# A change to a kernel

A Trainium2 kernel in raw Bass. Each change is traced through the code before it is run; then its result is given, and at the end why.

## The inputs

From the reference program:

~~~python
D_MODEL = 2048
BATCH = 1
SEQ = 256
DEPTH = 1
HEAD_DIM = 128
N_ATTN_HEADS = 8
ATTN_WIDTH = N_ATTN_HEADS * HEAD_DIM
N_CONV_GROUPS = 8
CONV_CH = N_CONV_GROUPS * HEAD_DIM
MIX_WIDTH = ATTN_WIDTH + CONV_CH
IN_COLS = 3 * ATTN_WIDTH + 2 * CONV_CH
CONV_K = 31
MOBA_BLOCK = 256
MOBA_TOPK = 3
Q_CHUNK = 128
D_FF = -(-8 * D_MODEL // (3 * 256)) * 256
N_MOD = 6
RMS_EPS = 1e-6
LN_EPS = 1e-5
NEG_INF = -1e30
CTX_LEN = 256
GRID_W = 64
N_MIXERS = 3
MIXER_NA = 0
MIXER_GMLP = 1
MIXER_CONV = 2
NA_HEADS = 16
HEAD_DIM_2 = D_MODEL // NA_HEADS
WIN_H = 8
WIN_W = 16
QROWS = 2
GM_WIDTH = 2 * D_MODEL
GM_GROUPS = 16
GM_GROUP_DIM = GM_WIDTH // GM_GROUPS
GM_CHUNK = 128
FFN_DIM = 5504
EPS = 1e-6
_drawn_inputs = setup_inputs
def setup_inputs(seed=0):
    out = dict(first_inputs(seed))
    for name, value in second_inputs(seed + 1).items():
        if name != "x":
            out[name + "_2"] = value
    return out
def setup_inputs(seed=0):
    import zlib
    import numpy as np
    out = dict(_drawn_inputs(seed))
    spreads = {}
    factors = {'mix_pre_g': 8.0,
     'mix_post_g': 8.0,
     'conv_b': 5.942,
     'conv_ln_g': 8.0,
     'conv_ln_b': 8.0,
     'ffn_pre_g': 7.252,
     'ffn_post_g': 8.0,
     'norm_mix_g_2': 8.0,
     'b_ada_2': 3.362,
     'na_q_g_2': 8.0,
     'na_k_g_2': 8.0,
     'na_rpb_2': 8.0,
     'ffn_conv_b_2': 42.974,
     'norm_ffn_g_2': 8.0}
    for name, (base, spread) in spreads.items():
        noise = np.random.default_rng([zlib.crc32(name.encode()), seed]).standard_normal(out[name].shape)
        drawn = base * np.exp(spread * noise) if base else spread * noise
        out[name] = __import__('jax').numpy.asarray(drawn.astype(out[name].dtype))
    for name, factor in factors.items():
        out[name] = (out[name] * factor).astype(out[name].dtype)
    return out
~~~

## The kernel

This version passes the check below. Parts that the changes do not touch are left out, as marked.

~~~python
from contextlib import ExitStack
import concourse.bass as bass
from concourse import mybir
F32 = mybir.dt.float32
F32R = mybir.dt.float32r
ALU = mybir.AluOpType
ACT = mybir.ActivationFunctionType
AX = mybir.AxisListType.X
P = 128
D = 2048
KD = D // P
SEQ = 256
NT = SEQ // P
HD = 128
C = 512
# ... lines 16 to 20 left out
TAPS = 31
# ... lines 22 to 26 left out
GRID = 64
# ... lines 28 to 35 left out
T_AG = 0
# ... lines 37 to 46 left out
def program(nc, ins, out):
    ctx = ExitStack()
    with ctx:
        names = [0]
        base = -(-nc.sbuf_base // 64) * 64
        def at(name, shape, offset, dt=F32):
            return nc.alloc_sbuf_tensor_at(name, shape, dt, offset=base + offset)
        KB = 1024
# ... lines 55 to 67 left out
        acc0 = at("acc0", [P, D], 112 * KB)
        acc1 = at("acc1", [P, D], 120 * KB)
# ... lines 70 to 73 left out
        u_pad = at("u_pad", [P, H1, PADT], 144 * KB)
        causal = at("causal", [P, NT, SEQ], 154 * KB)
        cvec = at("cvec", [P, 24 + H1 * TAPS], 156 * KB)
# ... lines 77 to 83 stand in the diff
        k_t = at("k_t", [P, GH, 2 * SEQ], E + 4 * KB)
        v_n = at("v_n", [P, 2 * NT, C], E + 12 * KB)
        p_t = at("p_t", [P, 2, C], E + 20 * KB)
        bias_t = at("bias_t", [P, 2, SEQ], E + 24 * KB)
        diag = at("diag", [P, 4, P], E + 24 * KB)
        ctx_n = [at("ctx_n0", [P, D], E + 8 * KB), at("ctx_n1", [P, D], E - 4 * KB)]
# ... lines 90 to 119 left out
        ada_rows = at("ada_rows", [P, C], E + 22 * KB)
        sums = at("sums", [P, C], E + 24 * KB)
        last_hi = at("last_hi", [P, RING, TILE], 128 * KB, F32R)
        last_lo = at("last_lo", [P, RING, TILE], 144 * KB, F32R)
        last_f_hi = at("last_f_hi", [P, RING, SEQ], 160 * KB, F32R)
# ... lines 125 to 142 stand in the diff
        sel = at("sel", [P, 32], S0 + 5760)
        folded = at("folded", [P, 2, D // 32], E + 25 * KB)
        folded_2 = at("folded_2", [P, 2, D // 32], S0 + 5184)
        assert base + S0 + 5888 <= nc.sbuf_usable_end
        ps = ctx.enter_context(nc.psum_tensor("ps", [P, 8, C], F32))
# ... lines 148 to 150 left out
        TABLE_ROWS = H2 * DR // TABLE_PARTS
# ... lines 152 to 154 left out
        def sem(name):
            return ctx.enter_context(nc.semaphore(name))
# ... lines 157 to 169 left out
        sel_ready = sem("sel_ready")
        fold_ready = sem("fold_ready")
        rows_landed = sem("rows_landed")
        norm_landed = sem("norm_landed")
        xt_done = sem("xt_done")
        xt_used = sem("xt_used")
        hf_ready = sem("hf_ready")
# ... lines 177 to 183 stand in the diff
        post_landed = sem("post_landed")
        out_landed = sem("out_landed")
        const_ready = sem("const_ready")
        pool_step = sem("pool_step")
# ... lines 188 to 196 left out
        hlo_ready = sem("hlo_ready")
# ... lines 198 to 287 left out
        EIGHTHS = 8
        EC = D // EIGHTHS
        START_TILES = 3 * CT
        START_GROUPS = 4 * EIGHTHS
# ... lines 292 to 309 left out
        def _(sp):
            def tile_cols(T, j, w, j2, col, width=C):
# ... lines 312 to 314 left out
                sp.wait_ge(lo_ready, T + j + 1)
                sp.dma_start(dst, src).then_inc(raw_landed[s], 16)
            def tile_rows(T, j, w, row, half):
                s = j % RING
                src = w[bass.ds(row, P), half * TILE:(half + 1) * TILE]
                sp.wait_ge(lo_ready, T + j + 1)
                sp.dma_start(raw[:, s, :], src).then_inc(raw_landed[s], 16)
            def tile_in(n, chunk, j):
                s = n % RING
                sp.wait_ge(lo_ready, n + 1)
                sp.dma_start(raw[:, s, :], ins["w_in_tiles"][chunk * CT + j]).then_inc(raw_landed[s], 16)
            def unit(w, sec, n, row, half):
                src = w[bass.ds(row, P), sec * D + half * TILE:sec * D + (half + 1) * TILE]
                sp.wait_ge(ada_used, n + 1)
                sp.dma_start(ada[:, half, :], src).then_inc(ada_landed[half], 16)
# ... lines 330 to 336 left out
            def mixer_tile(n):
                if n < START_TILES:
                    tile_in(n, ag_chunk(*((0, 0), (0, 1), (1, 0))[n % 3]), n // 3)
                elif n < T_QKV1:
                    tile_in(n, ag_chunk(1, 1), n - START_TILES)
                elif n < T_OUT1:
                    i, j = (n - T_QKV1) // (3 * CT), (n - T_QKV1) % (3 * CT)
# ... lines 344 to 350 stand in the diff
                sp.dma_start(slots[slot_of(g)][:, :, :], ins["ada_first"][g]).then_inc(first_landed[slot_of(g)], 16)
            for g in range(4):
# ... lines 353 to 359 stand in the diff
                first_group(4 * e + 2)
                first_group(4 * e + 3)
                mixer_tile(3 * e + 1)
                mixer_tile(3 * e + 2)
            for n in range(START_TILES, T_FF1):
                mixer_tile(n)
# ... lines 366 to 472 left out
            def out_part(t, c0, width):
                cs = slice(c0, c0 + width)
                sp.dma_start(out[0, t * P:(t + 1) * P, cs], x[:, t, cs]).then_inc(out_landed, 16)
            for t in (1, 0):
                sp.wait_ge(x_half, 2 * PH_DOWN2 + 2 - t)
                out_part(t, 0, TILE)
            for t in (1, 0):
                sp.wait_ge(x_part, NT + 2 - t)
                out_part(t, TILE, C)
                sp.wait_ge(x_ready, 2 * PH_DOWN2 + 2 - t)
                out_part(t, TILE + C, C)
            sp.wait_ge(out_landed, 16 * 3 * NT)
        @block.gpsimd
        def _(pool):
            steps = [0]
            def link(ins_):
# ... lines 489 to 509 stand in the diff
            for c in range(4):
                link(pool.memset(pick_c[32 * c:32 * c + 1, :, c:c + 1], 1.0))
            pool.sem_inc(const_ready, 1)
            link(pool.memset(causal[:, :, :], 0.0))
            pool.affine_select(out=causal[:, :, :], in_=causal[:, :, :], compare_op=ALU.is_ge, fill=NEG, base=0,
                               pattern=[[P, NT], [-1, SEQ]], channel_multiplier=1).then_inc(const_ready, 1)
            def group(g):
                slot, (sec, k) = slot_of(g), rows_of(g)
                src = ins["ada_w"][0][k * P:(k + 1) * P, sec * D:(sec + 1) * D].rearrange("p (r n) -> p r n", r=4)
                if slot == 4 and g < START_GROUPS + 3:
                    pool.wait_ge(hlo_ready, EIGHTHS)
                elif g < START_GROUPS + 3:
                    pool.wait_ge(group_done, START_GROUPS - 4 + slot + 1)
                else:
                    pool.wait_ge(group_done, g - 2)
                pool.dma_start(slots[slot][:, :, :], src).then_inc(slot_landed[slot], 16)
            pool.memset(u_pad[:, :, 0:TAPS - 1], 0.0).then_inc(const_ready, 1)
# ... lines 527 to 535 left out
            gates = [0]
            def broadcast_gate(row):
                for c in range(4):
# ... lines 539 to 549 stand in the diff
                if g in range(40, 48):
                    table_heads(2 * (g - 40))
                if g == 58:
                    pool.wait_ge(table_landed, 16 * H2)
                    link(pool.tensor_scalar(tab[:, :], tab[:, :], 1.0 / SCALE, None, ALU.mult))
            pool.wait_ge(acc_clear, 1)
            pool.dma_start(acc_s[0:1, :], ins["ada_b"][0:1, 4 * D:5 * D]).then_inc(scale_bias, 16)
            for k in range(KD):
                src = ins["ada_w"][0][k * P:(k + 1) * P, 4 * D:5 * D].rearrange("p (c n) -> p c n", c=2)
# ... lines 559 to 563 left out
            def bias_row(n, which, b, sec):
                acc = (acc0, acc1, tmp)[which]
                pool.wait_ge(acc_clear, n)
                pool.dma_start(acc[0:1, :], ins[b][0:1, sec * D:(sec + 1) * D]).then_inc(acc_bias[which], 16)
            pool.dma_start(qg[:, :], ins["na_q_g_2"][0:1, :].to_broadcast([P, HD])).then_inc(norm_landed, 16)
            pool.dma_start(kg[:, :], ins["na_k_g_2"][0:1, :].to_broadcast([P, HD])).then_inc(norm_landed, 16)
# ... lines 570 to 578 left out
            W, WH = 16, 8
# ... lines 580 to 584 left out
            for n, tile in enumerate(MASK_AFTER):
# ... lines 586 to 590 left out
                link(pool.affine_select(out=v, in_=v, compare_op=ALU.is_ge, fill=NEG, base=WH,
                                        pattern=[[0, TABLE_ROWS], [1, GRID - W]], channel_multiplier=-1))
                v = skew_s[:, rows, W:GRID]
                link(pool.affine_select(out=v, in_=v, compare_op=ALU.is_gt, fill=NEG, base=WH - W,
                                        pattern=[[0, TABLE_ROWS], [-1, GRID - W]], channel_multiplier=1))
# ... lines 596 to 605 left out
            pool.wait_ge(hlo_ready, 36)
# ... lines 607 to 624 left out
        def _(act):
            steps = [0]
            def link(ins_):
                steps[0] += 1
                ins_.then_inc(act_step, 1)
                act.wait_ge(act_step, steps[0])
            def hi(T, j, sooner=0):
                s = j % RING
                act.wait_ge(raw_landed[s], T * (16 // RING) + 16 * (j // RING + 1))
                act.wait_ge(tile_used, T + (j + 1 - sooner))
                act.activation(w_hi[:, s, :], raw[:, s, :], ACT.Copy).then_inc(hi_ready, 1)
            def last_tile_hi(T, j):
                s = j % RING
                act.wait_ge(raw_landed[s], T * (16 // RING) + 16 * (j // RING + 1))
# ... lines 639 to 646 stand in the diff
            def std_of(ss, n):
                act.wait_ge(ss_ready, ss + 1)
                act.activation(stat[:, 36 + n % 4:37 + n % 4], stat[:, 32 + n % 4:33 + n % 4], ACT.Sqrt,
                               scale=1.0 / D, bias=eps_rms[:, :]).then_inc(std_ready, 1)
# ... lines 651 to 655 left out
            def modulated(n0, m_, s_, order, idx):
# ... lines 657 to 659 left out
                if n >= 2:
                    act.wait_ge(hlo_ready, n - 1)
                for k in range(nk):
                    s = act.activation(h_f[:, s_ % 2, k * w:(k + 1) * w], ps[:, 6 + b, k * w:(k + 1) * w], ACT.Identity,
                                       scale=cols[:, idx, k0 + k:k0 + k + 1], bias=cols[:, idx + 1, k0 + k:k0 + k + 1])
                s.then_inc(tr_free[b], 1)
            def ctx_modulated(e):
                for b in range(2):
                    act.wait_ge(tr_done[b], M["ctx"] + e + 1)
                    act.wait_ge(hlo_ready, 28 + 2 * e + b - 1)
                    for k in range(2):
                        kk = 4 * e + 2 * b + k
# ... lines 672 to 679 stand in the diff
            act.wait_ge(x_landed, 16)
            squares(x[:, 1, :], 0)
            std_of(0, 0)
            act.wait_ge(row_squared, 1)
            act.sem_inc(ss_ready, 1)
            std_of(1, 1)
            def evacuate_sums(e):
                b, m_ = sums_bank(e)
                act.wait_ge(group_done, 4 * e + 4)
                act.activation(sums[:, :], ps[:, 6 + b, :], ACT.Copy).then_inc(tr_free[b], 1)
            def start_hi(e):
                b, m_ = sums_bank(e)
                act.wait_ge(tr_free[b], m_ + 2)
                for k in range(2 * e, 2 * e + 2):
# ... lines 694 to 707 stand in the diff
                for last, b, dst in ((SH2_FIRST[-1], 1, sums), (SH2_LAST[-1], 1, sums)):
                    if n == tile_before(last) + RING + 1:
                        act.wait_ge(group_done, last + 1)
                        act.activation(dst[:, :], ps[:, 6 + b, :], ACT.Copy).then_inc(tr_free[b], 1)
                hi(T_AG, n)
            for n in range(START_TILES, START_TILES + 3):
                mixer_hi(n)
            def sigmoid_of_g(tiles):
                chunk_wait(T_AG, tiles)
# ... lines 717 to 720 left out
            def conv_products(times):
                for _ in range(times):
# ... lines 723 to 730 left out
                    for c in range(c0, c1):
                        dst, src, wv = conv_operands(c, tap)
                        if tap == 0:
                            s = act.activation(dst, src, ACT.Identity, scale=wv, bias=cvec[:, c:c + 1])
                        else:
# ... lines 736 to 742 stand in the diff
                    for r in range(4):
                        act.dma_start(post1[32 * r:32 * r + 32, :],
                                      ins["mix_post_g"][0:1, r * C:(r + 1) * C].to_broadcast([32, C])).then_inc(post_landed, 16)
# ... lines 746 to 788 left out
            def half_stats(norm, phase, ts=(1, 0)):
                if norm is None:
                    return
                for t in ts:
                    if norm:
                        y = ps[:, 4 * t:4 * t + 2, :].rearrange("p b n -> p (b n)")
                        link(act.activation(junk_h[:, :], y, ACT.Square, accum_out=stat[:, 44 + t:45 + t]))
                        act.activation(stat[:, 46 + t:47 + t], stat[:, 44 + t:45 + t], ACT.Identity,
                                       scale=1.0 / D, bias=eps_rms[:, :]).then_inc(half_squares, 1)
# ... lines 798 to 811 left out
            def y_stat(n, phase, t, Tend):
                y_first(phase, t, 1, Tend)
                act.activation(stat[:, 36 + n % 4:37 + n % 4], stat[:, 48 + t:49 + t], ACT.Sqrt,
                               scale=1.0 / D, bias=stat[:, 56 + t:57 + t]).then_inc(std_ready, 1)
# ... lines 816 to 1159 left out
        def _(dve):
            steps = [0]
            def link(ins_, off=0):
                steps[0] += 1
                ins_.then_inc(dve_step, 1)
                dve.wait_ge(dve_step, off + steps[0])
            def lo(T, j):
                s = j % RING
                dve.wait_ge(hi_ready, T + (j + 1))
                dve.tensor_tensor(w_lo[:, s, :], raw[:, s, :], w_hi[:, s, :].bitcast(F32), ALU.subtract).then_inc(lo_ready, 1)
# ... lines 1170 to 1173 left out
            def unit(n, k, half, vec, acc, then_ctx=None):
                dve.wait_ge(ada_landed[half], n * 8 + (16 - 8 * half - 40 * UNITS))
                dve.wait_ge(ada_used, n + 1)
                a = acc[:, half * TILE:(half + 1) * TILE]
                ins_ = dve.scalar_tensor_tensor(out=a, in0=ada[:, half, :], scalar=cact[:, bass.ds(k + vec * KD, 1)],
                                                in1=a, op0=ALU.mult, op1=ALU.add)
                if then_ctx is not None:
                    a2 = then_ctx[:, half * TILE:(half + 1) * TILE]
                    ins_ = dve.scalar_tensor_tensor(out=a2, in0=ada[:, half, :], scalar=cact[:, bass.ds(k + 2 * KD, 1)],
# ... lines 1183 to 1201 left out
            def shift_cols(M_, *idxs):
                for b in range(2):
                    dve.wait_ge(tr_done[b], M_ + 1)
                for b, (idx, c, k0, k1) in enumerate(halves_of(idxs)):
                    dve.tensor_copy(cols[:, idx, k0:k1], ps[:, 6, c:c + k1 - k0]).then_inc(tr_free[b], 1)
            def scale_cols(M_, g, *idxs, bank=6):
                for b in range(2):
                    dve.wait_ge(tr_done[b], M_ + 1)
                for b, (idx, c, k0, k1) in enumerate(halves_of(idxs)):
                    dve.scalar_tensor_tensor(out=cols[:, idx, k0:k1], in0=ps[:, bank, c:c + k1 - k0], scalar=1.0,
                                             in1=vecs[:, g + k0:g + k1], op0=ALU.add, op1=ALU.mult).then_inc(tr_free[b], 1)
            def read_row(n, post=None):
                dve.wait_ge(row_summed, n)
                if post is not None:
                    ins_ = dve.tensor_tensor(gate_row[:, :], ps[:, 6, :], post[:, :], ALU.mult)
# ... lines 1217 to 1224 left out
            def make_diag(n, slot):
                r = rows_rstd(n)
                dve.tensor_scalar(diag[:, slot, :], ident[:, :], r, None, ALU.mult).then_inc(xn_ready, 1)
            def split(n, b, m_, at_, f, hi_, lo_):
# ... lines 1229 to 1231 left out
                dve.tensor_tensor(lo_[at_], f, hi_[at_].bitcast(F32), ALU.subtract).then_inc(hlo_ready, 1)
# ... lines 1233 to 1236 left out
                      h_f[:, s_ % 2, 0:nk * w].rearrange("p (k n) -> p k n", k=nk), h_hi, h_lo)
            def split_ctx(e):
                for b in range(2):
# ... lines 1240 to 1250 stand in the diff
            make_diag(1, 0)
            dve.wait_ge(rstd_spread, 1)
            dve.tensor_copy(rstd_bc[:, :], ps[:, 7, 0:SEQ]).then_inc(rstd_read, 1)
            dve.wait_ge(rstd_read, 1)
            for n in range(8):
                e, t = n // 2, 1 - n % 2
                dve.wait_ge(xt_done, n + 1)
                dve.tensor_tensor(xn_t[:, 4 * e:4 * e + 4, t * P:(t + 1) * P],
                                  ps[:, n % 6, :].rearrange("p (k n) -> p k n", k=4),
                                  rstd_bc[:, t * P:(t + 1) * P].unsqueeze(1).to_broadcast([P, 4, P]), ALU.mult)\
                    .then_inc(xt_used, 1)
            dve.wait_ge(xt_used, 8)
# ... lines 1263 to 1272 left out
            def first_gate():
                dve.wait_ge(post_landed, 64)
                dve.wait_ge(group_done, G1_ALL[-1] + 1)
                dve.tensor_tensor(ada_rows[:, :], ps[:, 6, :], post1[:, :], ALU.mult).then_inc(tr_free[0], 1)
# ... lines 1277 to 1280 left out
            def start_lo(e):
                b, m_ = sums_bank(e)
                dve.wait_ge(tr_free[b], m_ + 2)
                if e >= 2:
                    dve.wait_ge(hlo_ready, e - 1)
                for k in range(2 * e, 2 * e + 2):
                    dve.tensor_scalar(h_f0[:, k % 4, :], xn_t[:, k, :], cols[:, 0, k:k + 1], cols[:, 1, k:k + 1],
# ... lines 1288 to 1290 left out
                dve.wait_ge(hf_ready, 2 * e + 2)
                dve.wait_ge(hhi_ready, e + 1)
# ... lines 1293 to 1304 stand in the diff
                if n == tile_before(G1_ALL[-1]) + RING + 2:
                    first_gate()
                if n == tile_before(SH2_LAST[-1]) + RING + 2:
                    second_shift()
                lo(T_AG, n)
# ... lines 1310 to 1322 left out
            def softmax(U, Mb, nkt, bias, landed, beside, tight=False):
# ... lines 1324 to 1345 left out
                for u in range(PER_GROUP):
# ... lines 1347 to 1350 left out
                    link(dve.reciprocal(stat[:, 6 + b:7 + b], stat[:, 4 + b:5 + b]), off[0])
# ... lines 1352 to 1354 left out
                        beside(u)
                    elif u + 1 < PER_GROUP:
# ... lines 1357 to 1363 stand in the diff
                for _ in range(times):
                    if taps_done[1] == len(CONV_ROUNDS):
# ... lines 1366 to 1874 left out
        def _(pe):
# ... lines 1876 to 1884 left out
            def chunk_tile(T, j0, j, targets, width=C, early=False, ts=range(NT), ready=None, o_free=None):
                s = (j0 + j) % RING
                pe.wait_ge(lo_ready, T + (j0 + j + 1 + RING))
                for (hi_, lo_, pair, use) in targets:
# ... lines 1889 to 1894 left out
                    for kk in range(2):
# ... lines 1896 to 1898 left out
                        for t in ts:
# ... lines 1900 to 1903 left out
                            mm = pe.matmul(o, lo_[:, k, a], wh, start=False, stop=(k == KD - 1))
# ... lines 1905 to 1920 left out
            def columns_tile(T, j0, j, pair, use, width=C, between=iter(())):
# ... lines 1922 to 1925 left out
                for kk in range(2):
                    k = 2 * j + kk
                    for g in range(width // P):
# ... lines 1929 to 1934 left out
                        mm = pe.matmul(o, w_lo[:, s, a], h_hi[:, k, :], start=False,
# ... lines 1936 to 1938 left out
            def wide_tile(T, j0, j, part, use, width=C, ts=BOTH, banks_free=lambda g: None, halfway=lambda: None):
# ... lines 1940 to 1943 left out
                for kk in range(2):
# ... lines 1945 to 1947 left out
                    for g in range(width // P):
# ... lines 1949 to 1953 left out
                        mm = pe.matmul(ps[:, 4 * part + g, n], w_lo[:, s, a], h_hi[:, k, n], start=False,
# ... lines 1955 to 1962 left out
            def to_columns(src, m_, groups=GH):
                for b in range(2):
                    bank_free(b, m_)
                    for g in range(2 * b, min(2 * b + 2, groups)):
                        for t in range(NT):
                            mm = pe.transpose(ps[:, 6 + b, (g % 2 * NT + t) * P:(g % 2 * NT + t + 1) * P],
                                              src[:, t, g * P:(g + 1) * P], ident[:, :])
                    mm.then_inc(tr_done[b], 1)
            def folded_columns(n, folds, m_, bank=6, of=folded):
# ... lines 1972 to 1974 left out
                for r in range(4):
                    mm = pe.matmul(ps[32 * r:32 * r + 32, bank, 0:n * KD], sel[:, :],
# ... lines 1977 to 1980 left out
            def sum_row(acc, bank):
                for c in range(4):
                    mm = pe.matmul(ps[32 * c:32 * c + 1, bank, :], ones[:, 0:1], acc[:, c * C:(c + 1) * C],
                                   start=True, stop=True)
                mm.then_inc(row_summed, 1)
            def rows(m_, s_, order, xn):
# ... lines 1987 to 1989 left out
                for k in range(nk):
                    kk = k0 + k
                    for o, t in enumerate(ts):
                        mm = pe.matmul(ps[:, 6 + b, (k * len(ts) + o) * P:(k * len(ts) + o + 1) * P],
                                       x[:, t, kk * P:(kk + 1) * P], diag[:, t, :], start=True, stop=True)
                mm.then_inc(tr_done[b], 1)
            def boundary(T, m_, xn, n0):
                def more(s_):
                    rows(m_, s_, ROWS_WIDE, xn)
                def tile(j, ts, halfway=lambda: None):
                    pe.wait_ge(hlo_ready, n0 + rows_done(ROWS_WIDE, j, ts))
# ... lines 2001 to 2017 left out
            def turn_tile(T, target, n0, j, ts):
                pe.wait_ge(hlo_ready, n0 + rows_done(ROWS_TURN, j, ts))
# ... lines 2020 to 2044 left out
            def down_turn(T, target, m_, xn, n0, between, beside):
# ... lines 2046 to 2067 left out
                beside(0)
                for j in range(5, CT):
                    tile(j, BOTH)
# ... lines 2071 to 2092 stand in the diff
                    yield
# ... lines 2094 to 2100 stand in the diff
            def rows_group(g):
                slot, (sec, k) = slot_of(g), rows_of(g)
                b = int(sec == 3)
                if g == G1_ALL[0]:
                    pe.wait_ge(tr_free[b], M["a_g1"])
                    for c in range(4):
                        pe.matmul(ps[32 * c:32 * c + 1, 6 + b, :], pick_c[:, 0, c:c + 1], ada_rows[:, :], start=True, stop=False)
                if g == SH2_FIRST[0]:
                    pe.wait_ge(tr_free[b], M["a_g1"])
                    pe.matmul(ps[:, 6 + b, :], ident[:, :], ada_rows[:, :], start=True, stop=False)
# ... lines 2111 to 2115 left out
                for r in range(4):
                    mm = pe.matmul(ps[32 * r:32 * r + 1, 6 + b, :], cact[:, k:k + 1], slots[slot][:, r, :],
                                   start=False, stop=last)
                    if last and r == 2:
                        mm.then_inc(tr_done[b], 1)
                mm.then_inc(group_done, 1)
            def pick_shift():
                pe.wait_ge(tr_free[1], M["a_sh2"] + 1)
                bank_free(0, M["a_sh2"])
                for k in range(4):
                    mm = pe.matmul(ps[:, 6, 4 * k:4 * k + 4], sums[:, k * P:(k + 1) * P], pick_c[:, 1, :],
                                   start=True, stop=True)
                mm.then_inc(tr_done[0], 1)
# ... lines 2129 to 2134 stand in the diff
                        mm = pe.transpose(ps[:, n % 6, k * P:(k + 1) * P], x[:, t, (4 * e + k) * P:(4 * e + k + 1) * P],
                                          ident[:, :])
                    mm.then_inc(xt_done, 1)
            def start_tile(n, between=iter(())):
                j = n // 3
                if n % 3 == 0:
                    pe.wait_ge(hlo_ready, j + 1)
                columns_tile(T_AG, n - j, j, n % 3, 0, between=between)
# ... lines 2143 to 2173 stand in the diff
                for g in range(START_GROUPS, GROUPS):
                    if tile_before(g) == n:
                        rows_group(g)
            def mixer_columns(n0, pair, use):
                for n in range(n0, n0 + CT):
                    columns_tile(T_AG, n0, n - n0, pair, use)
# ... lines 2180 to 2184 left out
            def attention(U, Mb, nkt, first, beside, tight=False, v_there=lambda: None):
# ... lines 2186 to 2190 left out
                def values(u):
# ... lines 2192 to 2196 left out
                    for k in range(key_tiles(u, nkt)):
                        o = ps[:, 3 if tight else 2 + u % 2, 0:P]
                        mm = pe.matmul(o, (v_1 if nkt == NT else v_n)[:, k, u // 2 * HD:(u // 2 + 1) * HD],
                                       (p_1 if nkt == NT else p_t)[:, u % 2, k * P:(k + 1) * P], start=(k == 0), stop=(k == key_tiles(u, nkt) - 1))
                    mm.then_inc(o_done, 1)
# ... lines 2202 to 2209 left out
                for u in range(PER_GROUP):
# ... lines 2211 to 2222 left out
                    for k in range(key_tiles(u, nkt)):
                        mm = pe.transpose(ps[:, 6 + u % 2, k * P:(k + 1) * P], prob_of(u, nkt)[:, k * P:(k + 1) * P],
                                          ident[:, :])
                    mm.then_inc(tr_done[u % 2], 1)
# ... lines 2227 to 2257 left out
            def row_product(wh, wl, fh, fl, half, first, last, ts, hold=None, cs=range(2)):
                for t in ts:
# ... lines 2260 to 2262 left out
                    for c in cs:
# ... lines 2264 to 2266 left out
                        mm = pe.matmul(o, fl[:, a], wh[:, c * C:(c + 1) * C], start=False, stop=last)
                return mm
            def last_rows(T, n, operands, beside=lambda step: None):
                steps_ = [*(((j,), (0, 1)) for j in range(n - 2)), ((n - 2, n - 1), (0,)), ((n - 2, n - 1), (1,))]
                for t in (1, 0):
                    for step, (js, cs) in enumerate(steps_):
                        for j in js:
# ... lines 2274 to 2277 left out
                            mm = row_product(wh, wl, fh, fl, 1, False, j == n - 1, (t,), cs=cs)
# ... lines 2279 to 2323 left out
            def columns_of_u(i, bank):
                pe.wait_ge(pair_free[1], i + (USE1["up1"] + 2))
                for g in range(GH):
                    for t in range(NT):
                        mm = pe.transpose(ps[:, bank + g // 2, (g % 2 * NT + t) * P:(g % 2 * NT + t + 1) * P],
# ... lines 2329 to 2407 left out
            def ctx_rows(e):
                pe.wait_ge(ctx_scaled, NT)
                for b in range(2):
                    bank_free(b, M["ctx"] + e)
                    for k in range(2):
                        kk = 4 * e + 2 * b + k
                        for t in range(NT):
                            mm = pe.transpose(ps[:, 6 + b, (k * NT + t) * P:(k * NT + t + 1) * P],
                                              ctx_n[t][:, kk * P:(kk + 1) * P], ident[:, :])
                    mm.then_inc(tr_done[b], 1)
# ... lines 2418 to 2470 left out
            wide_chunk(T, CT, 0, i + USE0["gate2"] + 1, TAILC)
            wide_chunk(T + 2 * CT, 0, 1, i + 1 + USE1["up2"], TAILC)
# ... lines 2473 to 2479 stand in the diff
def kernel(**inputs):
    import numpy as np
# ... lines 2482 to 2484 left out
    arrays, ins = {}, {}
    ada_w, w_in = np.asarray(inputs["ada_w"])[0], np.asarray(inputs["w_in"])[0]
    first = ada_w[:, :2 * D].reshape(2, 8, P, 2, 8, D // 8)
    def columns(*names):
        return np.concatenate([np.asarray(inputs[k]).reshape(-1, P).T for k in names], axis=1)
    conv_w = np.asarray(inputs["conv_w"])[0].reshape(TAPS, H1, P).transpose(2, 1, 0).reshape(P, H1 * TAPS)
# ... lines 2491 to 2499 stand in the diff
    for name in _INS:
        a = laid.get(name)
        if a is None:
            a = np.ascontiguousarray(inputs[name])
        arrays[f"in_{name}"] = a
        ins[name] = nc.dram_tensor(f"in_{name}", a.shape, mybir.dt.from_np(a.dtype), kind="ExternalInput").ap()
    out = nc.dram_tensor("out", (1, SEQ, D), F32, kind="ExternalOutput").ap()
    program(nc, ins, out)
    r = run_bass_kernel_spmd(nc, [arrays], core_ids=[0])
    return r.results[0]["out"]
~~~

## The check

Each version is built for the chip and then run in the instruction-level simulator with its race detector on. The run must end, and the outputs must be finite and agree with the reference within bounds. A version can fail by a data race, a semaphore race, a deadlock, NaN or inf, wrong values, a read of memory that it has not written, or a refusal by the build. The simulator fills memory that was never written with NaN and refuses most reads of bytes that still belong to an earlier tile. The race detector takes semaphore waits and drains, with what follows from them, as order. Queue order serves between TensorE's matmuls and transposes, except in the row-tile case below; on another engine it does not order a compute instruction's write after an earlier compute instruction's read, whatever the distance. It also counts as data races, when nothing orders them, two engines on one PSUM bank and 32-partition quadrant, reads included; two matmuls from different row tiles of one tiling mode into one bank and quadrant; and two Pool instructions in which different Q7 cores both read or both write the same 16 partitions, the cores being counted from each operand's start partition. A wait on an engine's compute instruction covers its earlier compute instructions. Most reads of SBUF or PSUM bytes last written under another tensor's name are refused, padding included.

## Change 1, to the kernel above

~~~diff
--- before.py
+++ after.py
@@ -77,7 +77,6 @@
         mean1 = at("mean1", [P, P], 158 * KB)
         rstd_ln = at("rstd_ln", [P, SEQ], 159 * KB)
         rstd_bc = at("rstd_bc", [P, SEQ], 196 * KB)
-        bias_c = at("bias_c", [P, 2, KD], 197 * KB)
         taps = at("taps", [P, 2, 4, SEQ], 168 * KB)
         E = 176 * KB
         q_t = at("q_t", [P, GH, SEQ], E)
@@ -125,18 +124,17 @@
         last_f_lo = at("last_f_lo", [P, RING, SEQ], 164 * KB, F32R)
         skew_s = at("skew_s", [GRID, H2 * DR, GRID], 148 * KB)
         S0 = 202 * KB
-        ident = at("ident", [P, P], S0)
-        ones = at("ones", [P, P], S0 + 512)
-        vecs = at("vecs", [P, 112], S0 + 1024)
-        cact = at("cact", [P, 48], S0 + 1472)
-        fcw = at("fcw", [P, 4, 86], S0 + 1664)
-        qg = at("qg", [P, HD], S0 + 3040)
-        kg = at("kg", [P, HD], S0 + 3552)
-        cols = at("cols", [P, 10, KD], S0 + 4064)
-        stat = at("stat", [P, 64], S0 + 4704)
-        eps_rms = at("eps_rms", [P, 1], S0 + 4960)
-        eps_ln = at("eps_ln", [P, 1], S0 + 4992)
-        pick = at("pick", [P, 32], S0 + 5024)
+        consts = at("consts", [P, 401], S0)
+        ident, ones, vecs = consts[:, 0:128], consts[:, 128:256], consts[:, 256:368]
+        bias_c, pick_1 = consts[:, 368:400].rearrange("p (a k) -> p a k", a=2), consts[:, 400:401]
+        cact = at("cact", [P, 48], S0 + 1632)
+        fcw = at("fcw", [P, 4, 86], S0 + 1824)
+        qg = at("qg", [P, HD], S0 + 3200)
+        kg = at("kg", [P, HD], S0 + 3712)
+        cols = at("cols", [P, 10, KD], S0 + 4224)
+        stat = at("stat", [P, 64], S0 + 4864)
+        eps_rms = at("eps_rms", [P, 1], S0 + 5120)
+        eps_ln = at("eps_ln", [P, 1], S0 + 5152)
         tab = at("tab", [DR * H2, LANES], S0 + 5184)
         pick_c = at("pick_c", [P, 2, 4], S0 + 5696)
         zero = at("zero", [P, 1], S0 + 5728)
@@ -177,7 +175,8 @@
         ada_used = sem("ada_used")
         acc_clear = sem("acc_clear")
         acc_bias = [sem(f"acc_bias{i}") for i in range(3)]
-        vec_landed = sem("vec_landed")
+        consts_landed = sem("consts_landed")
+        banks_clear = sem("banks_clear")
         small_landed = sem("small_landed")
         x_landed = sem("x_landed")
         ctx_landed = sem("ctx_landed")
@@ -344,7 +343,8 @@
                     tile_in(n, 2 * (j // CT) + i, j % CT)
                 else:
                     out_tile(T_OUT1, n - T_OUT1, w_out1, ORDER1)
-            sp.dma_start(x[:, :, :], ins["x"][0].rearrange("(t p) d -> p t d", p=P)).then_inc(x_landed, 16)
+            for t in (1, 0):
+                sp.dma_start(x[:, t, :], ins["x"][0, t * P:(t + 1) * P, :]).then_inc(x_landed, 16)
             def first_group(g):
                 if g >= 4:
                     sp.wait_ge(group_done, g - 3)
@@ -353,7 +353,13 @@
                 first_group(g)
             for n in range(3):
                 mixer_tile(n)
-            for e in range(1, EIGHTHS):
+                if n < 2:
+                    first_group(4 + n)
+            first_group(6)
+            first_group(7)
+            for n in range(3, 6):
+                mixer_tile(n)
+            for e in range(2, EIGHTHS):
                 first_group(4 * e)
                 first_group(4 * e + 1)
                 mixer_tile(3 * e)
@@ -489,21 +495,12 @@
                 steps[0] += 1
                 ins_.then_inc(pool_step, 1)
                 pool.wait_ge(pool_step, steps[0])
-            link(pool.memset(ident[:, :], 0.0))
             pool.memset(eps_rms[:, :], RMS_EPS)
             pool.memset(eps_ln[:, :], LN_EPS)
-            pool.memset(zero[:, :], 0.0)
-            pool.memset(ones[:, :], 1.0).then_inc(const_ready, 1)
-            pool.affine_select(out=ident[:, :], in_=ident[:, :], compare_op=ALU.not_equal, fill=1.0, base=0,
-                               pattern=[[-1, P]], channel_multiplier=1).then_inc(const_ready, 1)
+            pool.memset(zero[:, :], 0.0).then_inc(const_ready, 1)
             pool.memset(mean1[:, :], 1.0 / (H1 * HD)).then_inc(const_ready, 1)
             link(pool.memset(ada_rows[:, :], 0.0))
             pool.dma_start(ada_rows[4:28, :], ins["ada_b"].rearrange("a (r n) -> (a r) n", n=C)).then_inc(rows_landed, 16)
-            link(pool.memset(pick[:, :], 0.0))
-            link(pool.affine_select(out=pick[:, :], in_=pick[:, :], compare_op=ALU.not_equal, fill=1.0, base=-4,
-                                    pattern=[[-1, 32]], channel_multiplier=1))
-            for r in range(4):
-                link(pool.memset(pick[32 * r:32 * r + 1, :], 1.0))
             link(pool.memset(pick_c[:, :, :], 0.0))
             link(pool.affine_select(out=pick_c[:, :, :], in_=pick_c[:, :, :], compare_op=ALU.not_equal, fill=1.0, base=-12,
                                     pattern=[[-4, 2], [-1, 4]], channel_multiplier=1))
@@ -539,11 +536,11 @@
                     gates[0] += 1
                     pool.partition_broadcast(acc0[:, c * C:(c + 1) * C], row[32 * c:32 * c + 1, :]).then_inc(gate_ready, 1)
                     pool.wait_ge(gate_ready, gates[0])
-            pool.wait_ge(hlo_ready, EIGHTHS)
-            pool.dma_start(cvec[:, :], ins["conv_columns"]).then_inc(small_landed, 16)
-            pool.dma_start(fcw[:, :, :], ins["ffn_conv_columns"]).then_inc(small_landed, 16)
             for g in range(START_GROUPS, GROUPS):
                 group(g)
+                if g == START_GROUPS + 1:
+                    pool.dma_start(cvec[:, :], ins["conv_columns"]).then_inc(small_landed, 16)
+                    pool.dma_start(fcw[:, :, :], ins["ffn_conv_columns"]).then_inc(small_landed, 16)
                 if g == G1_ALL[-1] + 3:
                     pool.wait_ge(tr_free[0], M["a_g1"] + 1)
                     broadcast_gate(ada_rows)
@@ -639,8 +636,7 @@
                 act.activation(last_hi[:, s, :], raw[:, s, :], ACT.Copy).then_inc(hi_ready, 1)
             def chunk_wait(T, j):
                 act.wait_ge(tile_used, T + (j + RING))
-            act.dma_start(vecs[:, :], ins["vector_columns"]).then_inc(vec_landed, 16)
-            act.dma_start(bias_c[:, :, :], ins["first_bias_columns"]).then_inc(vec_landed, 16)
+            act.dma_start(consts[:, :], ins["constants"]).then_inc(consts_landed, 16)
             act.wait_ge(const_ready, 1)
             def squares(src, n):
                 act.activation(junk[:, :], src, ACT.Square, accum_out=stat[:, 32 + n % 4:33 + n % 4]).then_inc(ss_ready, 1)
@@ -672,8 +668,8 @@
                         s = act.activation(h_f[:, b, k * SEQ:(k + 1) * SEQ], ps[:, 6 + b, k * SEQ:(k + 1) * SEQ], ACT.Identity,
                                            scale=cols[:, 6, kk:kk + 1], bias=cols[:, 7, kk:kk + 1])
                     s.then_inc(tr_free[b], 1)
-            act.activation(stat[:, 60:61], ones[:, 0:1], ACT.Silu)
-            act.wait_ge(vec_landed, 32)
+            act.activation(stat[:, 60:61], zero[:, :], ACT.Silu)
+            act.wait_ge(consts_landed, 16)
             act.activation(cact[:, :], vecs[:, 0:48], ACT.Silu).then_inc(cact_ready, 1)
             link(act.activation(stat[:, 63:64], ones[:, 0:1], ACT.Copy))
             act.activation(stat[:, 60:61], stat[:, 63:64], ACT.Sqrt)
@@ -694,14 +690,17 @@
                     s = act.activation(h_hi[:, k, :], xn_t[:, k, :], ACT.Identity,
                                        scale=cols[:, 0, k:k + 1], bias=cols[:, 1, k:k + 1])
                 s.then_inc(hhi_ready, 1)
-            act.wait_ge(xt_used, 8)
             for e in range(EIGHTHS):
-                if e:
+                if e >= 2:
                     hi(T_AG, 3 * e)
                 evacuate_sums(e)
+                if e == 0:
+                    act.wait_ge(xt_used, 2)
+                elif e % 2 == 0:
+                    act.wait_ge(xt_used, e + 2)
                 start_hi(e)
-                if e == 0:
-                    hi(T_AG, 0)
+                if e < 2:
+                    hi(T_AG, 3 * e)
                 hi(T_AG, 3 * e + 1)
                 hi(T_AG, 3 * e + 2)
             def mixer_hi(n):
@@ -736,7 +735,7 @@
                             s = act.activation(taps[:, a % 2, c - c0, :], src, ACT.Copy, scale=wv)
                     s.then_inc(conv_prod, 1)
             sigmoid_of_g(START_TILES)
-            act.wait_ge(const_ready, 6)
+            act.wait_ge(const_ready, 5)
             act.wait_ge(small_landed, 32)
             for n in range(CT):
                 if n == 4:
@@ -1240,11 +1239,11 @@
                     k = 4 * e + 2 * b
                     split(28 + 2 * e + b, b, M["ctx"] + e + 1, (slice(None), slice(k, k + 2), slice(0, SEQ)),
                           h_f[:, b, :].rearrange("p (k n) -> p k n", k=2), hc_hi, hc_lo)
-            dve.wait_ge(const_ready, 2)
+            dve.memset(ps[:, 6:8, :], 0.0).then_inc(banks_clear, 1)
+            dve.wait_ge(consts_landed, 16)
             dve.tensor_reduce(sel[:, :], ident[:, :].rearrange("p (a j) -> p j a", j=32), AX, ALU.add).then_inc(sel_ready, 1)
-            dve.wait_ge(vec_landed, 32)
             link(dve.tensor_scalar(bias_c[:, 1, :], bias_c[:, 1, :], 1.0, None, ALU.add))
-            dve.wait_ge(x_landed, 16)
+            dve.wait_ge(x_landed, 32)
             dve.tensor_tensor_reduce(tmp[:, :], x[:, 0, :], x[:, 0, :], 1.0, 0.0, ALU.mult, ALU.add, stat[:, 33:34])\
                 .then_inc(row_squared, 1)
             make_diag(0, 1)
@@ -1293,12 +1292,12 @@
                 dve.tensor_tensor(h_lo[:, k, :], h_f0[:, f:f + 2, :], h_hi[:, k, :].bitcast(F32),
                                   ALU.subtract).then_inc(hlo_ready, 1)
             for e in range(EIGHTHS):
-                if e:
+                if e >= 2:
                     lo(T_AG, 3 * e)
                 first_cols(e)
                 start_lo(e)
-                if e == 0:
-                    lo(T_AG, 0)
+                if e < 2:
+                    lo(T_AG, 3 * e)
                 lo(T_AG, 3 * e + 1)
                 lo(T_AG, 3 * e + 2)
             def mixer_lo(n):
@@ -1357,7 +1356,7 @@
                         max_of(u + 1)
                         beside(u + 1)
             off = [0]
-            dve.wait_ge(const_ready, 6)
+            dve.wait_ge(const_ready, 5)
             dve.wait_ge(small_landed, 32)
             taps_done = [0, 0, 0]
             def conv_sums(times):
@@ -2071,22 +2070,20 @@
                     beside(j - RING)
             lat = (h_hi, h_lo)
             con = (hc_hi, hc_lo)
-            pe.wait_ge(const_ready, 2)
+            pe.wait_ge(consts_landed, 16)
             def group(g):
                 e, sec, half = g // 4, g // 2 % 2, g % 2
                 slot = slot_of(g)
                 b, m_ = sums_bank(e)
                 if g % 4 == 0 and e >= 2:
                     pe.wait_ge(tr_free[b], m_)
-                if g % 4 == 0 and e < 2:
-                    pe.matmul(ps[:, 6 + b, :], ident[:, :], ada_rows[:, :], start=True, stop=False)
                 pe.wait_ge(first_landed[slot], 16 * slot_uses(g))
                 for r in range(8):
                     k = 8 * half + r
                     c = 32 * (r % 4)
                     mm = pe.matmul(ps[c:c + 1, 6 + b, sec * EC:(sec + 1) * EC], cact[:, k:k + 1],
                                    slots[slot][:, r // 2, r % 2 * EC:(r % 2 + 1) * EC],
-                                   start=(e >= 2 and g % 4 == 0 and r < 4), stop=(sec == 1 and half == 1 and r >= 4))
+                                   start=(g % 4 == 0 and r < 4), stop=(sec == 1 and half == 1 and r >= 4))
                 mm.then_inc(group_done, 1)
             def pick_columns(e, after=0):
                 for _ in range(after):
@@ -2094,7 +2091,7 @@
                 b, m_ = sums_bank(e)
                 pe.wait_ge(tr_free[b], m_ + 1)
                 for o in range(4):
-                    mm = pe.matmul(ps[:, 6 + b, o:o + 1], sums[:, o * P:(o + 1) * P], pick[:, 28:29], start=True, stop=True)
+                    mm = pe.matmul(ps[:, 6 + b, o:o + 1], sums[:, o * P:(o + 1) * P], pick_1[:, :], start=True, stop=True)
                     if o == 3:
                         mm.then_inc(tr_done[b], 2)
                     yield
@@ -2129,6 +2126,8 @@
             def x_columns(n0, n1):
                 for n in range(n0, n1):
                     e, t = n // 2, 1 - n % 2
+                    if n < 2:
+                        pe.wait_ge(x_landed, 16 * (n + 1))
                     if n >= 6:
                         pe.wait_ge(xt_used, n - 5)
                     for k in range(4):
@@ -2143,31 +2142,38 @@
             def all_of(products):
                 for _ in products:
                     pass
-            pe.wait_ge(x_landed, 16)
             x_columns(0, 6)
             pe.wait_ge(cact_ready, 1)
-            pe.wait_ge(sel_ready, 1)
-            pe.wait_ge(const_ready, 4)
-            pe.wait_ge(rows_landed, 16)
+            pe.wait_ge(banks_clear, 1)
             group(0)
             pe.wait_ge(xn_ready, NT)
             pe.matmul(ps[:, 7, 0:SEQ], ones[:, :], diag[:, 0:NT, :].rearrange("p t n -> p (t n)"), start=True, stop=True)\
                 .then_inc(rstd_spread, 1)
             group(1)
+            group(2)
             x_columns(6, 8)
-            group(2)
             group(3)
             all_of(pick_columns(0))
             pe.wait_ge(rstd_read, 1)
-            for e in range(1, EIGHTHS):
+            start_tile(0)
+            group(4)
+            group(5)
+            start_tile(1)
+            group(6)
+            group(7)
+            start_tile(2, pick_columns(1, 10))
+            for e in range(2, EIGHTHS):
                 n, g = 3 * e - 3, 4 * e
-                start_tile(n)
                 group(g)
                 group(g + 1)
-                start_tile(n + 1)
+                start_tile(n)
                 group(g + 2)
                 group(g + 3)
-                start_tile(n + 2, pick_columns(e, 10))
+                start_tile(n + 1, pick_columns(e, 10))
+                start_tile(n + 2)
+            pe.wait_ge(sel_ready, 1)
+            pe.wait_ge(const_ready, 3)
+            pe.wait_ge(rows_landed, 16)
             def mixer_rest(n):
                 if n == tile_before(SH2_LAST[-1]) + 2:
                     pick_shift()
@@ -2473,7 +2479,7 @@
             K = FF2 // P
             down_phase(T_DOWN2, F_DOWN2, K, M["end"], ((0, USE0["gate2"] + NCH), (1, USE1["up2"] + NCH)), (1, USE1["up2"] + NCH),
                        [(1, (K - 1) // RING, None), (-(-(K + 1) // RING), (2 * K - RING) // RING, None)], RING)
-_INS = ["x", "ada_w", "ada_first", "ada_b", "vector_columns", "first_bias_columns", "conv_columns", "ffn_conv_columns",
+_INS = ["x", "ada_w", "ada_first", "ada_b", "constants", "conv_columns", "ffn_conv_columns",
         "mix_post_g", "w_in_tiles", "w_out", "ffn_post_g", "w_gate", "w_up", "w_down", "ctx_2",
         "w_ada_2", "b_ada_2", "na_w_qkv_2", "na_q_g_2", "na_k_g_2", "na_rpb_2", "na_w_o_2",
         "ffn_w_up_2", "ffn_w_down_2"]
@@ -2491,9 +2497,11 @@
     ffn_w = np.asarray(inputs["ffn_conv_w_2"])[0].reshape(3, -1, P).transpose(2, 0, 1)
     ffn_b = np.asarray(inputs["ffn_conv_b_2"]).reshape(1, -1, P).transpose(2, 0, 1)
     laid = {"ada_first": np.ascontiguousarray(first.transpose(4, 3, 0, 2, 1, 5)).reshape(32, P, 4, C),
-            "vector_columns": np.ascontiguousarray(columns("c", "c_2", "c_ctx_2", "mix_pre_g", "ffn_pre_g", "norm_mix_g_2",
-                                                           "norm_ffn_g_2")),
-            "first_bias_columns": np.ascontiguousarray(np.asarray(inputs["ada_b"])[0, :2 * D].reshape(2, KD, P).transpose(2, 0, 1)),
+            "constants": np.ascontiguousarray(np.concatenate([
+                np.eye(P, dtype=np.float32), np.ones((P, P), np.float32),
+                columns("c", "c_2", "c_ctx_2", "mix_pre_g", "ffn_pre_g", "norm_mix_g_2", "norm_ffn_g_2"),
+                np.asarray(inputs["ada_b"])[0, :2 * D].reshape(2 * KD, P).T,
+                (np.arange(P) % 32 == 0).astype(np.float32)[:, None]], axis=1)),
             "conv_columns": np.ascontiguousarray(np.concatenate([columns("conv_b", "conv_ln_g", "conv_ln_b"), conv_w], axis=1)),
             "ffn_conv_columns": np.ascontiguousarray(np.concatenate([ffn_w, ffn_b], axis=1)),
             "w_in_tiles": np.ascontiguousarray(w_in.reshape(CT, 2, P, 10, C).transpose(3, 0, 2, 1, 4)).reshape(10 * CT, P, TILE)}
~~~

### Trace

1. Hunks in order.
 - Layout: `bias_c`, `pick` and the separate constant tiles go; `consts` [P,401] holds `ident`, `ones`, `vecs`, `bias_c`, `pick_1`; `cact` to `eps_ln` move.
 - Semaphores: `vec_landed` becomes `consts_landed`; `banks_clear` is new.
 - SP: x is loaded by two DMAs, t=1 then t=0, both on `x_landed`.
 - SP: groups 4 to 7 and tiles 0 to 5 are reordered.
 - Pool: the ident, ones and pick builds go; `const_ready` has one increment fewer; the `cvec` and `fcw` loads move.
 - ACT: one constants DMA; Silu warm-up on `zero`; `xt_used` waits split; hi(3) moves; final const wait 5.
 - DVE: memset of banks 6 and 7; `x_landed` wait 32; lo(3) moves; const wait 5.
 - PE: seed matmuls go; start flags, `pick_1`, `x_landed` waits of 16 and 32, and a new tile/group order.
 - Host: `constants` is laid out.

2. Space and names. `consts` takes 401*4 = 1604 bytes, below 1632. `cact` ends at 1824, `fcw` at 1824+1376 = 3200, `qg` at 3712, `kg` at 4224, `cols` at 4864, `stat` at 5120; `eps_rms` and `eps_ln` end before `tab` at 5184. Host columns are 128+128+112+32+1 = 401, and the `bias_c` rearrange gives (2,16). One DMA writes them all under the name `consts`. PE, ACT and DVE each wait `consts_landed` 16, and there is a single increment of 16. This closes.

3. Does `pick_1` equal `pick[:, 28:29]`? The old column had ones at p = j+4 = 32 and at 0, 32, 64, 96. The new one has ones at p % 32 == 0. They are equal.

4. `const_ready` counts: zero 1, mean1 2, pick_c 3, causal 4, u_pad 5. The old PE wait of 4 for pick_c becomes 3, and the old 6 becomes 5. ACT's wait of 1 covers both eps memsets, which are earlier on Pool. `rows_landed`, `sel_ready` and `const_ready` 3 are now waited before the mixer tiles, whose `rows_group` holds the first printed PE reads of `ada_rows` and `pick_c`. Closed.

5. Banks 6 and 7 without the seed matmuls: does `evacuate_sums` read unwritten partitions? DVE's memset covers 128 partitions of both, and PE waits `banks_clear` 1 before group(0). In group(0), r = 0..3 start on partitions 0, 32, 64, 96, each clearing its own quadrant's bits. r = 4..7 accumulate. Group 2, in columns 256 to 511, finds clear bits and overwrites. The Trainium skill's PSUM page states this bit behaviour: a starting matmul clears the bank's bits on the quadrants it writes, not the data. Other partitions hold finite values, such as the zeros or, in bank 7, the rstd values, multiplied by zeros of `pick_1`. PE waits `rstd_read` before group(4) on bank 7. Values hold.

6. `sums` and `diag` share E+24 KB. PE reads `diag` before group(1). ACT writes `sums` only after `group_done` 4, so the read is covered.

7. `xt_used`: start_hi(0) and start_hi(1) read k 0..3, written by n = 0 and 1, and the wait is 2. e=2 reads k 4,5, written by n = 2,3, and the wait is 4. e=6 waits 8. All are sufficient.

8. Deadlock test, with the ring of 4 implied by the 16 KB of `last_hi`. SP group 4 waits `group_done` 1, 5 waits 2, 6 waits 3, 7 waits 4; PE's groups 0 to 3 need only the first four loads. Tile 4 waits for lo(0) and tile 5 for lo(1), both made before PE's group 8 is needed. PE start_tile(2) contains pick_columns(1), which waits for ACT's evacuation after group 7, reached after hi(2). At e=2 ACT's hi(6) needs tile 2 used, and PE has finished start_tile(2). SP's groups 8 and 9 before tile 6 wait `group_done` 5 and 6. At e=3 hi(9) needs tile 5 used, which PE does before group 12. The last trip uses tiles 18, 19, 20. No cycle appears.

9. `cvec` at 156 KB is now loaded after groups 32 and 33 are issued instead of explicitly behind `hlo_ready` 8. The lines that place `xn_t`, `h_f0` and `slot_of` are left out, so an overlap cannot be decided.

10. `x_landed`. SP runs `for t in (1, 0): sp.dma_start(x[:, t, :], ...).then_inc(x_landed, 16)` with no wait between. Both are in flight on one semaphore. ACT runs `act.wait_ge(x_landed, 16)` and then `squares(x[:, 1, :], 0)`. PE at n=0 waits `16 * (n + 1)` = 16 and transposes x[:, 1, :]. Can the 16 come from anything but the t=1 load? The Trainium skill's DMA page says that DMAs are not ordered by a shared queue, that each engine adds its own +1, and that two DMAs in flight on one semaphore let a partial wait pass early. For instance, 10 increments of the first and 6 of the second reach 16 while six engines' shares of x[:, 1, :] are still missing. Nothing else gates ACT: its `consts_landed` and `const_ready` waits say nothing about x.

11. Is this pattern closed elsewhere? `small_landed` is waited at 32 for two DMAs, and `post_landed` at 64 for four: full totals. `raw_landed[s]` and `first_landed[slot]` are per slot and gated by reuse waits. DVE's `x_landed` 32 is a full total too, and so is PE's at n=1. Only ACT's 16 and PE's 16 at n=0 are partial. Before the change one DMA made 16 a full total.

12. Weighing. The arithmetic, bank use and tile order hold. The fault is the partial wait at the head of ACT and PE: either x DMA's increments can meet the 16. It exists independently of later schedule and is met early. The same gap leaves the reads of x[:, 1, :] unordered with their DMA, so a data race is the second reading; a wait met by different increments is the first. Should the detector treat one queue's DMAs as finishing in order, the version would likely pass. The forecast is a semaphore race on `x_landed`.

Verdict before the run: it fails with a semaphore race (chance of passing: 24 in 100).

### Result

The version failed with a semaphore race.

~~~text
SemaphoreRace: PE (I-10807) waits for semaphore $140 x_landed >= 16, which can be met by SP (I-142) (incremented it to 16) and also by SP (I-143) (incremented it to 32): on hardware the wait may pass after either.
~~~

## Trying a fix

Step 10 of the trace found this. The SP instructions I-142 and I-143 are the loads of x[:, 1, :] and x[:, 0, :], and PE's I-10807 is the wait of 16 at n=0 in `x_columns`. ACT's wait of 16 has the same fault, so each load needs its own semaphore.

~~~diff
--- before.py
+++ after.py
@@ -180,4 +180,5 @@
         small_landed = sem("small_landed")
         x_landed = sem("x_landed")
+        x_last_landed = sem("x_last_landed")
         ctx_landed = sem("ctx_landed")
         post_landed = sem("post_landed")
@@ -345,5 +346,5 @@
                     out_tile(T_OUT1, n - T_OUT1, w_out1, ORDER1)
             for t in (1, 0):
-                sp.dma_start(x[:, t, :], ins["x"][0, t * P:(t + 1) * P, :]).then_inc(x_landed, 16)
+                sp.dma_start(x[:, t, :], ins["x"][0, t * P:(t + 1) * P, :]).then_inc((x_last_landed, x_landed)[t], 16)
             def first_group(g):
                 if g >= 4:
@@ -1244,5 +1245,6 @@
             dve.tensor_reduce(sel[:, :], ident[:, :].rearrange("p (a j) -> p j a", j=32), AX, ALU.add).then_inc(sel_ready, 1)
             link(dve.tensor_scalar(bias_c[:, 1, :], bias_c[:, 1, :], 1.0, None, ALU.add))
-            dve.wait_ge(x_landed, 32)
+            dve.wait_ge(x_landed, 16)
+            dve.wait_ge(x_last_landed, 16)
             dve.tensor_tensor_reduce(tmp[:, :], x[:, 0, :], x[:, 0, :], 1.0, 0.0, ALU.mult, ALU.add, stat[:, 33:34])\
                 .then_inc(row_squared, 1)
@@ -2128,5 +2130,5 @@
                     e, t = n // 2, 1 - n % 2
                     if n < 2:
-                        pe.wait_ge(x_landed, 16 * (n + 1))
+                        pe.wait_ge((x_last_landed, x_landed)[t], 16)
                     if n >= 6:
                         pe.wait_ge(xt_used, n - 5)
~~~

`x_landed` now counts only the load of x[:, 1, :], so 16 is its full total on ACT and at n=0 on PE. PE at n=1 waits `x_last_landed`, and DVE waits both, as its 32 did. The waits add no cycle, since neither load waits. The risks are a left-out wait on `x_landed`, the count of semaphores, and a fault hidden so far, chiefly the earlier `cvec` load at 156 KB, whose neighbours are not printed. Chance of passing: 77 in 100.

The patched version passed the check.

The run confirms that one semaphore per load clears the race; the patched version was not run on a chip. The patch cures the fault and keeps the split load. "so each load needs its own semaphore" is too strong: waits of 32 on ACT and PE would also close it, but the reads of `x[:, 1, :]` would then wait for the other load too. "whose neighbours are not printed" is false: `causal` at 154 KB and `mean1` at 158 KB are. The lines left out include those that place `xn_t` and `h_f0`.

## Why change 1 failed

The message says that either load can meet PE's wait of 16. The Trainium skill's DMA page gives the reason: a DMA's 16 increments come from engines that finish independently, so a partial total over two DMAs in flight does not show that the first has landed. Before the change a single DMA made 16 the full total.

The skill page reports stale reads on trn2 from this sharing, so stale reads of `x[:, 1, :]` are possible on a chip. This kernel on a chip: not run.

The trace in hindsight. The forecast was right. Step 10 decided it, and step 11 rightly sets apart the full total of 32 on DVE. Both hold.

Step 9 was left open on lines not printed. The patched version keeps that move of the `cvec` load, and the check finds no fault there. Step 5 rests on the unprinted `sums_bank` for which bank group(4) uses. The fallback in step 12, that the detector might treat one queue's DMAs as finishing in order, was a guess, and the message refutes it. The patched version also passes this check with the moved layout, bank clearing, counts and tile order in place.

To carry over. When one DMA is split into several on the same semaphore, check every wait on it. A wait below the full total of the DMAs in flight does not show that a particular one has landed, even when one queue issued them in order.
